# A change to a kernel

A Trainium2 kernel in raw Bass. Each change is traced through the code before it is run; then its result is given, and at the end why.

## The inputs

From the reference program:

~~~python
D_MODEL = 1024
BATCH = 1
SEQ = 256
DEPTH = 2
HEAD_DIM = 64
DIFF_HEADS = 4
FOX_HEADS = 8
DIFF_QK_WIDTH = 2 * DIFF_HEADS * HEAD_DIM
DIFF_V_WIDTH = DIFF_HEADS * 2 * HEAD_DIM
FOX_WIDTH = FOX_HEADS * HEAD_DIM
ROT_DIM = HEAD_DIM // 4
ROPE_THETA = 500000.0
Q_BLOCK = 128
N_GROUPS = 4
EXPERTS_PER_GROUP = 8
EXPERT_FF = 512
TOP_K_INNER = 2
EPS = 1e-6
SPLIT_SIZES = (DIFF_QK_WIDTH, DIFF_QK_WIDTH, DIFF_V_WIDTH, FOX_WIDTH, FOX_WIDTH, FOX_WIDTH, FOX_HEADS, 2 * D_MODEL)
IN_COLS = sum(SPLIT_SIZES)
kernel_name = "hybrid_diffattn_fox_hmoe_block"
_drawn_inputs = setup_inputs
def setup_inputs(seed: int = 0) -> dict:
    key = jax.random.key(seed)
    ks = jax.random.split(key, 26)
    f32 = jnp.float32
    L, D, d = DEPTH, D_MODEL, HEAD_DIM
    G, E, F = N_GROUPS, EXPERTS_PER_GROUP, EXPERT_FF
    def nrm(k, shape, scale):
        return jax.random.normal(k, shape, f32) * scale
    def gain(k, shape):
        return 1.0 + 0.05 * jax.random.normal(k, shape, f32)
    return {
        "x": jax.random.normal(ks[0], (BATCH, SEQ, D), f32),
        "positions": jnp.broadcast_to(jnp.arange(SEQ, dtype=jnp.int32), (BATCH, SEQ)),
        "ln1_g": gain(ks[1], (L, D)),
        "w_in": nrm(ks[2], (L, D, IN_COLS), D ** -0.5),
        "b_forget": 2.0 + 0.5 * jax.random.normal(ks[3], (L, FOX_HEADS), f32),
        "q_norm_diff_g": gain(ks[4], (L, d)),
        "k_norm_diff_g": gain(ks[5], (L, d)),
        "lam_q1": nrm(ks[6], (L, d), 0.1),
        "lam_k1": nrm(ks[7], (L, d), 0.1),
        "lam_q2": nrm(ks[8], (L, d), 0.1),
        "lam_k2": nrm(ks[9], (L, d), 0.1),
        "subln_g": gain(ks[10], (L, 2 * d)),
        "q_norm_fox_g": gain(ks[11], (L, d)),
        "k_norm_fox_g": gain(ks[12], (L, d)),
        "w_diff_out": nrm(ks[13], (L, DIFF_V_WIDTH, D), DIFF_V_WIDTH ** -0.5),
        "w_fox_out": nrm(ks[14], (L, FOX_WIDTH, D), FOX_WIDTH ** -0.5),
        "w_o": nrm(ks[15], (L, D, D), D ** -0.5),
        "ln2_g": gain(ks[16], (L, D)),
        "w_router_group": nrm(ks[17], (L, D, G), D ** -0.5),
        "b_router_group": nrm(ks[18], (L, G), 0.01),
        "w_router_expert": nrm(ks[19], (L, D, G * E), D ** -0.5),
        "b_router_expert": nrm(ks[20], (L, G * E), 0.01),
        "w_exp_gate": nrm(ks[21], (L, G, E, D, F), D ** -0.5),
        "w_exp_up": nrm(ks[22], (L, G, E, D, F), D ** -0.5),
        "w_exp_down": nrm(ks[23], (L, G, E, F, D), F ** -0.5),
    }
def setup_inputs(seed=0):
    import zlib
    import numpy as np
    out = dict(_drawn_inputs(seed))
    spreads = {}
    factors = {'lam_q2': 2.729, 'b_router_group': 3.937, 'b_router_expert': 3.041}
    for name, (base, spread) in spreads.items():
        noise = np.random.default_rng([zlib.crc32(name.encode()), seed]).standard_normal(out[name].shape)
        drawn = base * np.exp(spread * noise) if base else spread * noise
        out[name] = __import__('jax').numpy.asarray(drawn.astype(out[name].dtype))
    for name, factor in factors.items():
        out[name] = (out[name] * factor).astype(out[name].dtype)
    return out
~~~

## The kernel

This version passes the check below. Parts that the changes do not touch are left out, as marked.

~~~python
import math
from contextlib import ExitStack
import numpy as np
import concourse.bass as bass
from concourse import mybir
ALU = mybir.AluOpType
ACT = mybir.ActivationFunctionType
F32 = mybir.dt.float32
F32R = mybir.dt.float32r
I32 = mybir.dt.int32
AX = mybir.AxisListType
P = 128
D = 1024
T = 256
TT = T // P
L = 2
HD = 64
# ... lines 18 to 26 left out
G, EG = 4, 8
E = G * EG
FF = 512
KF = FF // P
NP = E // 2
CAP = 64
SCALE = HD ** -0.5
NEG = -1.0e30
SLOTS = 6
CHUNK = 4096
FZ = 6 * 512
AUG = HD + 2
FRONT = 14
DIFF_OUT, FOX_OUT, W_O = 10, 11, 12
# ... lines 41 to 50 stand in the diff
STATS = [1, 1] + 4 * [TT * 8] + [TT * DIFF] + [1, 1]
NORM1, QK0, SUBLN, NORM2 = 0, 2, 6, 7
def last_unit(s):
    if s < 0 or s >= MAPS:
        return None
    if s < 2 * DIFF:
        return s // 2 if s % 2 else None
    return DIFF + s - 2 * DIFF
def map_of_unit(u):
# ... lines 60 to 70 stand in the diff
                 lam_k2, subln_g, q_norm_fox_g, k_norm_fox_g, w_diff_out, w_fox_out, w_o, ln2_g, w_router_group,
                 b_router_group, w_router_expert, b_router_expert, w_exp_gate, w_exp_up, w_exp_down, out):
    with ExitStack() as ctx:
        def sb(name, shape, dt=F32):
# ... lines 75 to 80 left out
        ring, ring_split = sb_and_split("ring", [P, SLOTS, CHUNK])
# ... lines 82 to 103 left out
        extra = [vq[:, 0:CHUNK], gT[:, :, :].rearrange("p c t -> p (c t)")]
# ... lines 105 to 111 left out
        pick = carve(3584, TT * P).rearrange("p (t s) -> p t s", t=TT)
# ... lines 113 to 121 left out
        slot_no = sb("slot_no", [P, CAP])
# ... lines 123 to 128 left out
        lam_v = sb("lam_v", [P, 4, L, HD])
        lam_p = sb("lam_p", [P, 2, L, HD])
        lam_s = sb("lam_s", [P, 2, L])
# ... lines 132 to 136 left out
        br = sb("br", [P, L, G + E])
        w_route = sb("w_route", [P, L, KD, G + E])
# ... lines 139 to 156 left out
        lg = sb("lg", [P, TT, G + E])
# ... lines 158 to 167 left out
        gate = sb("gate", [P, TT, E])
        gate_over = sb("gate_over", [P, TT, E])
        place = sb("place", [P, TT, E])
        cnt = sb("cnt", [P, 1])
        flags = sb("flags", [1, 2], I32)
        flag_f = sb("flag_f", [1, 3])
        ps = ctx.enter_context(nc.psum_tensor("ps", [P, 8, 512], F32))
        slot_full = [sem(f"slot_full{i}") for i in range(SLOTS)]
# ... lines 176 to 180 left out
        lam_sums, lam_exp, angles_ready, sincos_ready = sem("lam_sums"), sem("lam_exp"), sem("angles_ready"), sem("sincos_ready")
# ... lines 182 to 184 left out
        fz_psum, fz_bent, fz_ln, logf_ready = sem("fz_psum"), sem("fz_bent"), sem("fz_ln"), sem("logf_ready")
# ... lines 186 to 205 left out
        ANGLES, ROWS, PARAMS, LATE = TT + 4, 3, 2 * L + 4, 4
        ov_passed = sem("ov_passed")
        extra_full = [sem(f"extra_full{i}") for i in range(EXTRA)]
        x_final, out_stored = sem("x_final"), sem("out_stored")
# ... lines 210 to 221 stand in the diff
            return memory[:, s, :].rearrange("p (c n) -> p c n", c=KF)
        def part_of(memory, s, q, n):
            return memory[:, s, CHUNK // QUARTERS * q:CHUNK // QUARTERS * (q + n)]
        def front_used(l, n):
# ... lines 226 to 229 left out
            if n < W_O:
                return y_psum, l * KD + 4 * (n - 9)
            return wo_psum, l * 4 + (n - W_O + 3)
        def pair_used(r, i):
            return (gu_psum, 4 * r + (i + 1)) if i < 4 else (down_psum, 2 * r + (i - 3))
        def of_layer(w, l):
            return w[bass.ds(l, 1)]
        block = ctx.enter_context(nc.Block())
        @block.sync
        def _(sp):
            cols = [0, 512, 3 * 512, 4 * 512, 2 * 512, 5 * 512] + [FZ + FOX + 512 * j for j in range(4)]
            def load(dst, src, landed):
                sp.dma_start(dst, src).then_inc(landed, 16)
            def to_all(a):
                flat = a.rearrange("l n -> (l n)").unsqueeze(0)
                return flat.broadcast_to([P, flat.shape[1]]).rearrange("p (l n) -> p l n", l=L)
            def first_params():
                for t in range(TT):
                    load(pos_i[:, t:t + 1], positions[:, P * t:P * (t + 1)].rearrange("b p -> p b"), angles_in)
                for i, g in enumerate((lam_q1, lam_k1, lam_q2, lam_k2)):
                    load(lam_v[:, i, :, :], to_all(g), angles_in)
# ... lines 251 to 261 left out
            def router_params():
                load(br[:, :, 0:G], to_all(b_router_group), late_in)
                load(br[:, :, G:G + E], to_all(b_router_expert), late_in)
                load(w_route[:, :, :, 0:G].rearrange("p l c n -> p (l c) n"),
                     w_router_group.rearrange("l (c p) n -> p (l c) n", p=P), late_in)
                load(w_route[:, :, :, G:G + E].rearrange("p l c n -> p (l c) n"),
                     w_router_expert.rearrange("l (c p) n -> p (l c) n", p=P), late_in)
            def front(l, first):
                for n in range(FRONT):
                    held = [m for m in range(n) if SLOT_OF[m] == SLOT_OF[n]]
# ... lines 272 to 278 stand in the diff
                    elif n < W_O:
                        dst = by_f(SLOT_OF[n])
                        src = of_layer([w_diff_out, w_fox_out][n - 10], l).rearrange("a (c p) n -> p (a c) n", p=P)
                    else:
                        h = 512 * (n - W_O)
                        src = of_layer(w_o, l)[:, :, h:h + 512].rearrange("a (c p) n -> p (a c) n", p=P)
                    sp.dma_start(dst, src).then_inc(slot_full[SLOT_OF[n]], 16)
# ... lines 286 to 289 left out
            def experts(l):
                def pair_chunk(p, i):
                    w = [w_exp_gate, w_exp_up, w_exp_down][i // 2][bass.ds(l * E + 2 * p, 2)]
                    if i < 4:
# ... lines 294 to 314 stand in the diff
                        sp.wait_ge(*pair_used(l * NP + p - 1, i))
                        pair_chunk(p, i)
                most = sp.value_load(flags[0:1, 0:1], min_val=0, max_val=T)
                before = sp.value_load(flags[0:1, 1:2], min_val=0, max_val=L)
                with sp.If(most > CAP):
                    def load_expert(e):
                        for i in range(3):
                            w = [w_exp_gate, w_exp_up, w_exp_down][i]
                            src = w[bass.ds(l * E + e, 1)].rearrange("a (c p) n -> p (a c) n", p=P)
                            sp.dma_start(by_k(i) if i < 2 else by_f(i), src).then_inc(ov_loaded, 16)
                    sp.wait_ge(down_psum, l * (2 * NP) + 2 * NP)
                    load_expert(0)
                    with sp.Fori(1, E) as e:
                        sp.wait_ge(ov_down, before * (4 * E) + 4 * e)
                        load_expert(e)
                    sp.wait_ge(ov_down, before * (4 * E) + 4 * E)
                    sp.sem_inc(ov_passed, 1)
            first_params()
            front(0, True)
            with sp.Fori(0, L - 1) as l:
# ... lines 335 to 337 left out
            sp.wait_ge(x_final, 1)
            sp.dma_start(out.rearrange("b (t p) d -> p (b t) d", p=P), xr[:, :, :]).then_inc(out_stored, 16)
            sp.wait_ge(out_stored, 16)
        @block.gpsimd
        def _(pool):
            pool.memset(ident[:, :], 0.0)
            pool.memset(tri[:, :], 1.0)
            pool.memset(tri_strict[:, :], 1.0)
            pool.memset(ones[:, :], 1.0)
            pool.memset(mask[:, :], 0.0)
            pool.memset(minus_half[:, :], -0.5)
# ... lines 349 to 355 stand in the diff
                               pattern=[[-1, P]], channel_multiplier=1)
            pool.affine_select(out=tri[:, :], in_=tri[:, :], compare_op=ALU.is_ge, fill=0.0, base=0,
                               pattern=[[1, P]], channel_multiplier=-1)
            pool.affine_select(out=tri_strict[:, :], in_=tri_strict[:, :], compare_op=ALU.is_gt, fill=0.0, base=0,
                               pattern=[[1, P]], channel_multiplier=-1)
            for at in (0, 2 * P):
                last = pool.affine_select(out=mask[:, at:at + P], in_=mask[:, at:at + P], compare_op=ALU.is_ge,
# ... lines 363 to 365 left out
            with pool.Fori(0, L) as l:
                for k, n in enumerate(STATS):
                    pool.wait_ge(meansq_ready, l * len(STATS) + k + 1)
                    pool.tensor_tensor(meansq_eps[:, k, 0:n], meansq[:, k, 0:n], eps[:, 0:n], ALU.add)
                    pool.drain()
                    pool.tensor_tensor(rstd[:, k, 0:n], meansq_eps[:, k, 0:n], minus_half[:, 0:n],
# ... lines 372 to 383 stand in the diff
                    if q == 0:
                        act.wait_ge(*front_full(l, n))
                        before = [m for m in range(n) if HI_SLOT[m] == HI_SLOT[n]]
                        if before:
                            act.wait_ge(*front_used(l, before[-1]))
                        elif n == W_O:
                            act.wait_ge(*front_used(l, 9))
# ... lines 391 to 403 stand in the diff
                               ACT.Copy).then_inc(fz_w_hi, 1)
                split_hi(1, 0, 2)
                split_hi(1, 2, 2)
                for j in range(6):
                    for t in range(TT):
                        act.wait_ge(tok_psum, l * 12 + 2 * j + t + 1)
                        src = ps[:, t, :]
                        if j < 2:
                            dst = qk_diff[:, j, t, :]
                        elif j < 4:
                            dst, src = qk_fox[:, j - 2, t, :, 0:HD], src.rearrange("p (m d) -> p m d", m=8)
                        else:
                            dst = val[:, t, 512 * (j - 4):512 * (j - 3)]
                        act.activation(dst, src, ACT.Copy).then_inc(tok_sb, 1)
                    if j < 5:
                        split_hi(j + 2, 0, 2)
                        split_hi(j + 2, 2, 2)
                    if j == 1:
                        act.wait_ge(fz_bent, l + 1)
                        act.activation(fz_e[:, :], fz_n[:, :], ACT.Exp)
# ... lines 424 to 429 left out
                for s in range(MAPS + 2):
                    if s < MAPS:
                        buf = rows[:, s % 4, :]
                        act.wait_ge(max_ready, l * MAPS + s + 1)
                        act.activation(buf[:, 0:P], buf[:, 0:P], ACT.Exp, bias=neg_max[:, s, 0:1],
                                       accum_out=row_sum[:, s, 0:1])
                        act.activation(buf[:, P:3 * P], buf[:, P:3 * P], ACT.Exp, bias=neg_max[:, s, 1:2],
# ... lines 437 to 450 left out
                    if s in HI_STEP:
                        split_hi(*HI_STEP[s])
                split_hi(W_O, 0, 2)
# ... lines 454 to 457 left out
                split_hi(W_O, 2, 2)
                for b in range(4):
# ... lines 460 to 462 left out
                    if b >= 2:
                        split_hi(W_O + 1, 2 * (b - 2), 2)
# ... lines 465 to 471 left out
                act.activation(pg[:, :, :], pg[:, :, :], ACT.Exp)
                act.activation(pe_[:, :, :], pe_[:, :, :], ACT.Exp).then_inc(route_exp, 1)
# ... lines 474 to 481 left out
                with act.Fori(0, NP) as p:
                    pair(l * NP + p)
                most = act.value_load(flags[0:1, 0:1], min_val=0, max_val=T)
                before = act.value_load(flags[0:1, 1:2], min_val=0, max_val=L)
                with act.If(most > CAP):
                    with act.Fori(0, E) as e:
                        for f in range(KF):
                            act.wait_ge(ov_gu, before * (4 * E) + 4 * e + (f + 1))
                            act.activation(over_act[:, f, :], ps[:, f, 0:T], ACT.Silu).then_inc(ov_silu, 1)
        @block.vector
        def _(dve):
            done = dve.drain
# ... lines 494 to 499 stand in the diff
                dve.tensor_scalar(angle[:, 0, t, :], freq[:, :], pos_f[:, t:t + 1], None, ALU.mult)
            done()
            big = 12582912.0
            dve.tensor_scalar(turns[:, 0, :, :], angle[:, 0, :, :], 1.0 / (2 * math.pi), big, ALU.mult, ALU.add)
            dve.tensor_scalar(turns[:, 1, :, :], angle[:, 0, :, :], 1.0 / (2 * math.pi), 0.25, ALU.mult, ALU.add)
            done()
            dve.tensor_scalar(turns[:, 1, :, :], turns[:, 1, :, :], big, None, ALU.add)
            done()
            dve.tensor_scalar(turns[:, :, :, :], turns[:, :, :, :], -big, None, ALU.add)
# ... lines 509 to 514 left out
            parts.append(float(np.float32(rest)))
            for part in parts:
                dve.scalar_tensor_tensor(out=angle[:, :, :, :].rearrange("p a t j -> p (a t j)"),
                                         in0=turns[:, :, :, :].rearrange("p a t j -> p (a t j)"), scalar=-part,
                                         in1=angle[:, :, :, :].rearrange("p a t j -> p (a t j)"),
                                         op0=ALU.mult, op1=ALU.add)
                done()
            dve.tensor_scalar(angle[:, 1, :, :], angle[:, 1, :, :], math.pi / 2, None, ALU.add)
# ... lines 523 to 532 stand in the diff
            for l in range(L):
                dve.tensor_scalar(sub_gain[:, l:l + 1], gains[:, 2 * L * KD + l:2 * L * KD + l + 1],
                                  1.0 - lam_init(l), None, ALU.mult)
            done()
            for l in range(L):
                dve.tensor_scalar(neg_lam[:, l:l + 1], neg_lam[:, l:l + 1], -lam_init(l), None, ALU.add)
# ... lines 539 to 541 left out
            with dve.Fori(0, L) as l:
                def square_mean(k, t):
                    dve.tensor_tensor_reduce(out=hn[:, t, :], in0=xr[:, t, :], in1=xr[:, t, :], scale=1.0 / D, scalar=0.0,
                                             op0=ALU.mult, op1=ALU.add,
# ... lines 546 to 549 left out
                def split_lo(n, q, quarters):
                    dve.wait_ge(w_hi, l * SPLITS + (QUARTERS * n + q + quarters))
                    dve.tensor_tensor(part_of(ring_split, SLOT_OF[n], q, quarters), part_of(ring, SLOT_OF[n], q, quarters),
                                      part_of(ring_split, HI_SLOT[n], q, quarters).bitcast(F32),
                                      ALU.subtract).then_inc(w_lo, quarters)
                dve.tensor_copy(sub_gain_now[:, :], sub_gain[:, bass.ds(l, 1)])
                for t in range(TT):
# ... lines 557 to 562 stand in the diff
                        last = dve.scalar_tensor_tensor(out=h_lo[:, c, :], in0=ps[:, b, (c % 2) * T:(c % 2 + 1) * T],
# ... lines 564 to 571 stand in the diff
                                  w_fz_hi[:, :, :].bitcast(F32), ALU.subtract).then_inc(fz_w_lo, 1)
                split_lo(1, 0, 2)
                split_lo(1, 2, 2)
                def forget_bent():
                    dve.wait_ge(fz_psum, l + 1)
                    dve.tensor_scalar(fz_z[:, :], ps[0:FOX, 7, 0:T], bf[:, bass.ds(l, 1)], None, ALU.add)
# ... lines 578 to 582 left out
                def forget_log():
                    dve.wait_ge(fz_ln, l + 1)
                    dve.tensor_tensor(fz_n[:, :], fz_z[:, :], fz_e[:, :], ALU.subtract).then_inc(logf_ready, 1)
                for j in range(4):
# ... lines 587 to 596 left out
                                                 op0=ALU.mult, op1=ALU.mult)
                    done()
                    k = QK0 + j
                    dve.tensor_reduce(meansq[:, k, :], squares.rearrange("p (m d) -> p m d", d=HD), AX.X,
# ... lines 601 to 606 stand in the diff
                        dve.tensor_tensor(heads[t], heads[t], scale, ALU.mult)
                    done()
                    gain = qk_gain[:, j, bass.ds(l, 1), :].broadcast_to([P, 8, HD])
                    for t in range(TT):
                        last = dve.tensor_tensor(heads[t], heads[t], gain, ALU.mult)
                    if j < 2:
                        done()
                        for t in range(TT):
                            sin, cos = [sincos[:, i, t:t + 1, :].broadcast_to([P, 8, HALF]) for i in range(2)]
# ... lines 616 to 621 left out
                        for t in range(TT):
                            a, b = heads[t][:, :, 0:HALF], heads[t][:, :, HALF:ROT]
                            dve.tensor_tensor(a, rot[:, 0, t], rot[:, 1, t], ALU.subtract)
                            last = dve.tensor_tensor(b, rot[:, 2, t], rot[:, 3, t], ALU.add)
# ... lines 626 to 629 left out
                            dve.tensor_scalar(qk_fox[:, 0, t, :, HD], cum, 1.0 / SCALE, None, ALU.mult)
                            dve.memset(qk_fox[:, 0, t, :, HD + 1], 1.0)
                            dve.memset(qk_fox[:, 1, t, :, HD], 1.0)
                            last = dve.tensor_scalar(qk_fox[:, 1, t, :, HD + 1], cum, -1.0 / SCALE, None, ALU.mult)
# ... lines 634 to 641 stand in the diff
                                        ps[:, 7, T:T + TT * FOX]).then_inc(logf_sb, 1)
                split_lo(6, 0, 2)
                split_lo(6, 2, 2)
                for b in range(4):
# ... lines 646 to 657 left out
                for s in range(MAPS + 2):
                    if s < MAPS:
# ... lines 660 to 664 left out
                        dve.scalar_tensor_tensor(out=buf, in0=ps[:, 2 + s % 2, 0:3 * P], scalar=SCALE,
                                                 in1=mask[:, :], op0=ALU.mult, op1=ALU.add)
                        done()
                        dve.tensor_reduce(neg_max[:, s, 0:1], buf[:, 0:P], AX.X, ALU.max, negate=True)
                        dve.tensor_reduce(neg_max[:, s, 1:2], buf[:, P:3 * P], AX.X, ALU.max,
                                          negate=True).then_inc(max_ready, 1)
                    u = last_unit(s - 1)
                    if u is not None:
                        dve.wait_ge(exp_done, l * MAPS + s)
                        if u < DIFF:
# ... lines 675 to 677 left out
                            dve.tensor_scalar(row_inv[:, m2, :], row_inv[:, m2, :], neg_lam[:, bass.ds(l, 1)], None,
# ... lines 679 to 683 left out
                            for q, (a, b) in enumerate(((0, P), (P, 3 * P))):
                                last = dve.scalar_tensor_tensor(
                                    out=rows[:, m2 % 4, a:b], in0=rows[:, m2 % 4, a:b], scalar=row_inv[:, m2, q:q + 1],
                                    in1=rows[:, m1 % 4, a:b], op0=ALU.mult, op1=ALU.add)
# ... lines 688 to 691 left out
                    if u is not None:
# ... lines 693 to 697 left out
                        else:
                            m = u - DIFF
                            dve.tensor_tensor(hn[:, :, 512 + HD * m:512 + HD * (m + 1)],
                                              ps[:, 6 + u % 2, 0:128].rearrange("p (t d) -> p t d", t=TT),
                                              row_inv[:, s - 2, :].unsqueeze(2).broadcast_to([P, TT, HD]),
                                              ALU.mult).then_inc(pv_sb, 1)
                    if s == 10:
# ... lines 705 to 709 left out
                        dve.tensor_reduce(meansq[:, SUBLN, 0:TT * DIFF],
                                          sub_squares.rearrange("p t (h d) -> p (t h) d", h=DIFF), AX.X,
                                          ALU.add).then_inc(meansq_ready, 1)
                    if s == 12:
                        dve.wait_ge(rstd_ready, l * len(STATS) + SUBLN + 1)
                        for t in range(TT):
                            o = hn[:, t, 0:512].rearrange("p (h d) -> p h d", h=DIFF)
                            sc = rstd[:, SUBLN, DIFF * t:DIFF * (t + 1)].unsqueeze(2).broadcast_to([P, DIFF, 2 * HD])
                            last = dve.tensor_tensor(o, o, sc, ALU.mult)
                        last.then_inc(subln_ready, 1)
                    if s in LO_STEP:
                        split_lo(*LO_STEP[s])
# ... lines 722 to 724 left out
                def gated(branch, b):
                    g = gT[:, KD * branch + 2 * b:KD * branch + 2 * b + 2, :].rearrange("p c t -> p (c t)")
                    dve.wait_ge(y_psum, l * KD + (4 * branch + b + 1))
                    dve.scalar_tensor_tensor(out=g, in0=g, scalar=1.0, in1=ps[:, 4 + b if branch else DIFF_BANK[b], :],
                                             op0=ALU.add, op1=ALU.mult)
                def merged_low(b):
                    dve.wait_ge(merged_hi_ready, l * 4 + b + 1)
                    dve.tensor_tensor(merged_lo[:, 2 * b:2 * b + 2, :], gT[:, 2 * b:2 * b + 2, :],
                                      merged_hi[:, 2 * b:2 * b + 2, :].bitcast(F32),
                                      ALU.subtract).then_inc(merged_lo_ready, 1)
                for s in range(MAPS + 2, max(LO_STEP) + 1):
# ... lines 736 to 744 stand in the diff
                    gated(1, b)
                    done()
                    dve.tensor_tensor(gT[:, 2 * b:2 * b + 2, :], gT[:, 2 * b:2 * b + 2, :],
                                      gT[:, KD + 2 * b:KD + 2 * b + 2, :], ALU.add).then_inc(sum_ready, 1)
# ... lines 749 to 751 left out
                split_lo(W_O + 1, 0, 2)
                split_lo(W_O + 1, 2, 2)
                def residual(t, h):
                    dve.wait_ge(wo_psum, l * 4 + 2 * t + h + 1)
                    xh = xr[:, t, 512 * h:512 * (h + 1)]
                    dve.scalar_tensor_tensor(out=xh, in0=ps[:, 4 + 2 * t + h, :], scalar=0.5, in1=xh, op0=ALU.mult,
                                             op1=ALU.add)
                def transposed(t):
                    g2 = gains[:, bass.ds(l * KD + L * KD, KD // 2)].unsqueeze(2).broadcast_to([P, KD // 2, P])
# ... lines 761 to 775 left out
                for t in range(TT):
                    dve.tensor_tensor(lg[:, t, :], ps[:, 4 + t, 0:G + E],
                                      br[:, bass.ds(l, 1), :].rearrange("p a n -> p (a n)"), ALU.add)
                done()
                def bc(a, n):
                    return a.broadcast_to([P, TT, n])
                def first_of(onehot, score, best, n):
                    for t in range(TT):
                        dve.scalar_tensor_tensor(out=rk[:, t, 0:n], in0=score[:, t], scalar=best[:, t, :],
                                                 in1=rank_w[:, 0:n], op0=ALU.is_equal, op1=ALU.mult)
                    done()
                    dve.tensor_reduce(r1[:, :, 3:4], rk[:, :, 0:n], AX.X, ALU.max)
                    done()
                    dve.tensor_tensor(onehot, rk[:, :, 0:n], bc(r1[:, :, 3:4], n), ALU.is_equal)
                    done()
                dve.tensor_reduce(r1[:, :, 0:1], lg[:, :, 0:G], AX.X, ALU.max)
# ... lines 792 to 794 left out
                for t in range(TT):
                    dve.tensor_tensor(gsel[:, t], lg[:, t, G:G + E].rearrange("p (g e) -> p e g", g=G),
                                      ohg[:, t:t + 1, :].broadcast_to([P, EG, G]), ALU.mult)
                done()
                dve.tensor_reduce(lg_e[:, :, :], gsel[:, :, :, :], AX.X, ALU.add)
                done()
                dve.tensor_reduce(r1[:, :, 1:2], lg_e[:, :, :], AX.X, ALU.max)
# ... lines 802 to 804 left out
                dve.scalar_tensor_tensor(out=gsel[:, :, :, 0], in0=oh1[:, :, :], scalar=NEG, in1=lg_e[:, :, :],
                                         op0=ALU.mult, op1=ALU.add)
                done()
                dve.tensor_reduce(r1[:, :, 2:3], gsel[:, :, :, 0], AX.X, ALU.max)
                done()
                first_of(oh2[:, :, :], gsel[:, :, :, 0], r1[:, :, 2:3], EG)
                dve.tensor_tensor(oh1[:, :, :], oh1[:, :, :], oh2[:, :, :], ALU.add)
                done()
                for t in range(TT):
                    last = dve.tensor_tensor(chosen[:, t], ohg[:, t, :].unsqueeze(2).broadcast_to([P, G, EG]),
                                             oh1[:, t:t + 1, :].broadcast_to([P, G, EG]), ALU.mult)
                last.then_inc(chosen_ready, 1)
                dve.wait_ge(route_exp, l + 1)
                dve.tensor_reduce(r1[:, :, 0:1], pg[:, :, :], AX.X, ALU.add)
                dve.tensor_reduce(r1[:, :, 1:2], pe_[:, :, :], AX.X, ALU.add)
# ... lines 820 to 826 left out
                dve.tensor_reduce(r1[:, :, 2:3], pe_[:, :, :], AX.X, ALU.add)
# ... lines 828 to 834 left out
                for t in range(TT):
                    dve.tensor_tensor(gate[:, t, :].rearrange("p (g e) -> p g e", g=G), chosen[:, t],
                                      pe_[:, t:t + 1, :].broadcast_to([P, G, EG]), ALU.mult)
                dve.wait_ge(pos_psum, l + 1)
# ... lines 839 to 860 stand in the diff
                        for e in range(2):
                            last = dve.tensor_scalar(pick_gate[:, t, CAP * e:CAP * (e + 1)], slot_no[:, :],
                                                     place[:, t, bass.ds(2 * p + e, 1)],
                                                     gate[:, t, bass.ds(2 * p + e, 1)], ALU.is_equal, ALU.mult)
                    last.then_inc(pg_ready, 1)
                def gathered(r):
                    g2 = gains[:, bass.ds(l * KD + L * KD, KD)].unsqueeze(2).broadcast_to([P, KD, P])
# ... lines 868 to 879 left out
                def add_pair(r):
                    for g in range(4):
# ... lines 882 to 884 left out
                        dve.tensor_tensor(xh, xh, ps[:, 6 + h, :], ALU.add).then_inc(comb_added, 1)
                def pair(p, first, last):
                    r = l * NP + p
# ... lines 888 to 890 left out
                        add_pair(r - 1)
                    hidden(r)
                    spread_out(r)
                    if not last:
# ... lines 895 to 901 stand in the diff
                    pair(p, False, False)
                pair(NP - 1, False, True)
                add_pair(l * NP + NP - 1)
                most = dve.value_load(flags[0:1, 0:1], min_val=0, max_val=T)
                before = dve.value_load(flags[0:1, 1:2], min_val=0, max_val=L)
                with dve.If(most > CAP):
                    with dve.Fori(0, E) as e:
                        for f in range(KF):
                            dve.wait_ge(ov_silu, before * (4 * E) + 4 * e + (f + 1))
                            dve.tensor_tensor(over_hid[:, f, :], over_act[:, f, :], ps[:, f, T:2 * T],
                                              ALU.mult).then_inc(ov_hid, 1)
                        for g in range(4):
                            t, h = g // 2, g % 2
                            dve.wait_ge(ov_down, before * (4 * E) + 4 * e + (g + 1))
                            xh = xr[:, t, 512 * h:512 * (h + 1)]
                            dve.scalar_tensor_tensor(out=xh, in0=ps[:, 4 + g, :],
                                                     scalar=gate_over[:, t, bass.ds(e, 1)], in1=xh, op0=ALU.mult,
                                                     op1=ALU.add).then_inc(ov_added, 1)
# ... lines 920 to 922 left out
        def _(pe):
            mm = nc.tensor.matmul
            def group(out_ap, pairs):
                for i, (a, b) in enumerate(pairs):
                    last = mm(out_ap, a, b, start=(i == 0), stop=(i == len(pairs) - 1))
# ... lines 928 to 941 left out
            with pe.Fori(0, L) as l:
# ... lines 943 to 950 left out
                def chunk(n, columns, by=by_k):
                    hi, lo = by(HI_SLOT[n], ring_split), by(SLOT_OF[n], ring_split)
# ... lines 953 to 958 left out
                def project(j, also=None):
                    def before(c):
                        if j == 0 and c % 2 == 0:
                            pe.wait_ge(h_lo_ready, l * 4 + (c // 2 + 1))
                        if c % 4 == 0:
                            split_done(j, 2 + c // 2)
                    for t in range(TT):
                        if also and t == TT - 1:
                            pe.wait_ge(also, l + 1)
                        if j >= 1:
                            pe.wait_ge(tok_sb, l * 12 + 2 * (j - 1) + t + 1)
                        group3(ps[:, t, :], list(zip(h_tile(t), chunk(j, slice(0, 512)))),
                               before if t == 0 else None).then_inc(tok_psum, 1)
                project(0)
                pe.wait_ge(fz_w_lo, l + 1)
# ... lines 974 to 990 stand in the diff
                        for t in range(TT):
                            last = nc.tensor.transpose(ps[:, 2 + b, T * k + P * t:T * k + P * (t + 1)],
                                                       qk_diff[:, k, t, P * b:P * (b + 1)], ident[:, :])
                    last.then_inc(qkT_psum, 1)
                project(5)
# ... lines 996 to 1091 left out
                def router_logits(t):
                    pe.wait_ge(hT_act, l * 2 + t + 1)
                    pe.wait_ge(hT_dve, l * 2 + t + 1)
                    last = group(ps[:, 4 + t, 0:G + E],
                                 [(hT[:, c, P * t:P * (t + 1)],
                                   w_route[:, bass.ds(l, 1), c, :].rearrange("p a n -> p (a n)")) for c in range(KD)])
                    if t == TT - 1:
                        last.then_inc(logits_psum, 1)
                for g in range(4):
                    t, h = g // 2, g % 2
                    def before(c):
                        if h == 0 and c % 2 == 0:
                            pe.wait_ge(merged_lo_ready, l * 4 + (c // 2 + 1))
                        if c % 4 == 0:
                            split_done(W_O + h, 2 + c // 2)
                    m = [(merged_hi[:, c, P * t:P * (t + 1)], merged_lo[:, c, P * t:P * (t + 1)]) for c in range(KD)]
                    group3(ps[:, 4 + g, :], list(zip(m, chunk(W_O + h, slice(0, 512)))),
# ... lines 1109 to 1117 left out
                group(ps[:, 6, 0:E], [(tri_strict[:, :], ch[0])])
                group(ps[:, 6, E:2 * E], [(ones[:, :], ch[0]), (tri_strict[:, :], ch[1])])
                group(ps[:, 6, 2 * E:3 * E], [(ones[:, :], ch[0]), (ones[:, :], ch[1])]).then_inc(pos_psum, 1)
                def gather(r):
                    pe.wait_ge(pick_ready, r + 1)
                    for c in range(KD):
                        last = group(ps[:, c // 4, P * (c % 4):P * (c % 4 + 1)],
                                     [(hn[:, t, P * c:P * (c + 1)], pick[:, t, :]) for t in range(TT)])
                        if c % 4 == 3:
                            last.then_inc(gather_psum, 1)
                def both(bank, parts):
                    for i, (a, b) in enumerate(parts):
                        for e in range(2):
                            half = slice(CAP * e, CAP * (e + 1))
                            last = mm(ps[half, bank, :], a[:, half], b[e], start=(i == 0), stop=(i == len(parts) - 1))
                        yield i, last
                def pair(p, first, last):
                    r = l * NP + p
                    if first:
# ... lines 1137 to 1143 stand in the diff
                        pe.wait_ge(*pair_full(l, p, 2 * i))
                        ws = weights(2 * i) + weights(2 * i + 1)
                        for c, done_c in both(2 + i, [(xg[:, 2 * (c % 4) + c // 4, :], ws[c]) for c in range(KD)]):
                            if c == 3:
# ... lines 1148 to 1162 left out
                    pe.wait_ge(hidT_sb, r + 1)
                    for h in range(2):
                        pe.wait_ge(*pair_full(l, p, 4 + h))
                        for f, done_f in both(4 + h, [(hidT[:, f, :], weights(4 + h)[f]) for f in range(KF)]):
# ... lines 1167 to 1173 stand in the diff
                    for g in range(4):
                        t, h = g // 2, g % 2
                        if g >= 2:
                            pe.wait_ge(comb_added, 4 * r + (g - 1))
# ... lines 1178 to 1181 left out
                with pe.Fori(2, NP - 1) as p:
                    pair(p, False, False)
                pair(NP - 1, False, True)
                combine(l * NP + NP - 1, NP)
                most = pe.value_load(flags[0:1, 0:1], min_val=0, max_val=T)
                before = pe.value_load(flags[0:1, 1:2], min_val=0, max_val=L)
                with pe.If(most > CAP):
                    def over(e, first):
                        n = before * (4 * E) + 4 * e
                        pe.wait_ge(ov_loaded, before * (48 * E) + 48 * e + 48)
# ... lines 1192 to 1197 left out
                        if first:
                            pe.wait_ge(comb_added, l * (4 * NP) + 4 * NP)
# ... lines 1200 to 1207 left out
                    with pe.Fori(1, E) as e:
# ... lines 1209 to 1230 left out
~~~

## The check

Each version is built for the chip and then run in the instruction-level simulator with its race detector on. The run must end, and the outputs must be finite and agree with the reference within bounds. A version can fail by a data race, a semaphore race, a deadlock, NaN or inf, wrong values, a read of memory that it has not written, or a refusal by the build. The simulator fills memory that was never written with NaN and refuses most reads of bytes that still belong to an earlier tile.

## Change 1, to the kernel above

~~~diff
--- before.py
+++ after.py
@@ -41,10 +41,10 @@
 SLOT_OF = [(n + 2) % 3 for n in range(FRONT)]
 HI_SLOT = [4 + n % 2 for n in range(W_O)] + [3, 4]
 HT_SLOT = 3
-PAIR_SLOT = [1, 5, 2, 3, 0, 4]
+PAIR_SLOT = [[1, 5, 2, 3, 0, 4], [0, 4, 1, 5, 2, 3]]
 EXTRA = 2
 FRONT_FILLS = [SLOT_OF.count(s) for s in range(SLOTS)]
-LAYER_FILLS = [FRONT_FILLS[s] + NP - (s in PAIR_SLOT[:EXTRA]) for s in range(SLOTS)]
+LAYER_FILLS = [FRONT_FILLS[s] + NP - (s in PAIR_SLOT[1][:EXTRA]) for s in range(SLOTS)]
 QUARTERS = 4
 SPLITS = FRONT * QUARTERS
 DIFF_BANK = [2, 3, 0, 1]
@@ -60,11 +60,12 @@
     return 2 * u + 1 if u < DIFF else 2 * DIFF + u - DIFF
 HI_STEP = {0: (7, 0, 2), 1: (7, 2, 2)}
 LO_STEP = {}
-for _n in range(8, W_O):
+for _n in range(8, 11):
     _a = 4 * (_n - 7)
     HI_STEP.update({_a - 1: (_n, 0, 2), _a: (_n, 2, 1), _a + 1: (_n, 3, 1)})
     LO_STEP.update({_a: (_n, 0, 1), _a + 1: (_n, 1, 2), _a + 2: (_n, 3, 1)})
-LO_STEP.update({1: (7, 0, 2), 2: (7, 2, 2)})
+HI_STEP.update({16: (11, 0, 2), 17: (11, 2, 2)})
+LO_STEP.update({1: (7, 0, 2), 2: (7, 2, 2), 17: (11, 0, 2), 18: (11, 2, 2)})
 def lam_init(l):
     return 0.8 - 0.6 * math.exp(-0.3 * l)
 def hybrid_trunk(nc, x, positions, ln1_g, w_in, b_forget, q_norm_diff_g, k_norm_diff_g, lam_q1, lam_k1, lam_q2,
@@ -210,12 +211,16 @@
         def front_full(l, n):
             s = SLOT_OF[n]
             return slot_full[s], (l * LAYER_FILLS[s] + SLOT_OF[:n + 1].count(s)) * 16
+        def is_pair(p, n):
+            return isinstance(p, int) and p == n
+        def pair_slot(p, i):
+            return PAIR_SLOT[0 if is_pair(p, 0) else 1][i]
         def pair_full(l, p, i):
-            if i < EXTRA and isinstance(p, int) and p == 1:
+            if is_pair(p, 1) and i < EXTRA:
                 return extra_full[i], (l + 1) * 16
-            s = PAIR_SLOT[i]
-            passed = 0 if i >= EXTRA or (isinstance(p, int) and p == 0) else 1
-            return slot_full[s], (l * LAYER_FILLS[s] + p + (FRONT_FILLS[s] + 1 - passed)) * 16
+            s = pair_slot(p, i)
+            missed = 1 if i < EXTRA and not is_pair(p, 0) else 0
+            return slot_full[s], (l * LAYER_FILLS[s] + p + (FRONT_FILLS[s] + 1 - missed)) * 16
         def by_k(s, memory=ring):
             return memory[:, s, :].rearrange("p (c n) -> p c n", c=KD)
         def by_f(s, memory=ring):
@@ -272,7 +277,7 @@
                     if held:
                         sp.wait_ge(*front_used(l, held[-1]))
                     elif not first:
-                        sp.wait_ge(*pair_used(l * NP - 1, PAIR_SLOT.index(SLOT_OF[n])))
+                        sp.wait_ge(*pair_used(l * NP - 1, PAIR_SLOT[1].index(SLOT_OF[n])))
                     dst = by_k(SLOT_OF[n])
                     if n < 10:
                         src = of_layer(w_in, l)[:, :, cols[n]:cols[n] + 512].rearrange("a (c p) n -> p (a c) n", p=P)
@@ -294,21 +299,22 @@
                         src = w.rearrange("a (c k p) n -> p k (a c) n", k=2, p=P)[:, i % 2]
                     else:
                         src = w[:, :, 512 * (i % 2):512 * (i % 2 + 1)].rearrange("a (c p) n -> p (a c) n", p=P)
-                    first_extra = isinstance(p, int) and p == 1 and i < EXTRA
-                    dst = extra[i] if first_extra else ring[:, PAIR_SLOT[i], :]
+                    first_extra = is_pair(p, 1) and i < EXTRA
+                    dst = extra[i] if first_extra else ring[:, pair_slot(p, i), :]
                     sp.dma_start(dst.rearrange("p (c n) -> p c n", c=8), src).then_inc(
-                        extra_full[i] if first_extra else slot_full[PAIR_SLOT[i]], 16)
+                        extra_full[i] if first_extra else slot_full[pair_slot(p, i)], 16)
                 for i in range(6):
-                    held = [m for m in range(FRONT) if PAIR_SLOT[i] in (SLOT_OF[m], HI_SLOT[m])]
+                    held = [m for m in range(FRONT) if pair_slot(0, i) in (SLOT_OF[m], HI_SLOT[m])]
                     sp.wait_ge(*front_used(l, held[-1]))
                     pair_chunk(0, i)
                 for i in range(EXTRA):
                     pair_chunk(1, i)
                 for i in range(EXTRA, 6):
-                    sp.wait_ge(*pair_used(l * NP, i))
+                    sp.wait_ge(*pair_used(l * NP, PAIR_SLOT[0].index(pair_slot(1, i))))
                     pair_chunk(1, i)
                 for i in range(6):
-                    sp.wait_ge(*pair_used(l * NP + (0 if i < EXTRA else 1), i))
+                    sp.wait_ge(*(pair_used(l * NP, PAIR_SLOT[0].index(pair_slot(2, i))) if i < EXTRA
+                                 else pair_used(l * NP + 1, i)))
                     pair_chunk(2, i)
                 with sp.Fori(3, NP) as p:
                     for i in range(6):
@@ -349,7 +355,7 @@
             pool.memset(eps[:, :], EPS)
             for j in range(HALF):
                 pool.memset(freq[:, j:j + 1], float(np.float32(THETA) ** np.float32(-2.0 * j / ROT)))
-            pool.iota(slot_no[:, :], [[1, CAP]], 0, 0, allow_small_or_imprecise_dtypes=True)
+            pool.iota(slot_no[:, :], [[1, CAP]], 1, 0, allow_small_or_imprecise_dtypes=True)
             pool.iota(rank_w[:, :], [[-1, EG]], EG, 0, allow_small_or_imprecise_dtypes=True)
             pool.drain()
             pool.affine_select(out=ident[:, :], in_=ident[:, :], compare_op=ALU.not_equal, fill=1.0, base=0,
@@ -372,12 +378,12 @@
                                        ALU.pow).then_inc(rstd_ready, 1)
         @block.scalar
         def _(act):
+            act.wait_ge(lam_sums, 1)
+            act.activation(lam_s[:, :, :], lam_s[:, :, :], ACT.Exp).then_inc(lam_exp, 1)
             act.wait_ge(gains_psum, 1)
             act.activation(gains[:, :], ps[:, 0, 0:2 * L * KD + L], ACT.Copy).then_inc(gains_sb, 1)
             act.wait_ge(angles_ready, 1)
             act.activation(sincos[:, :, :, :], angle[:, :, :, :], ACT.Sin).then_inc(sincos_ready, 1)
-            act.wait_ge(lam_sums, 1)
-            act.activation(lam_s[:, :, :], lam_s[:, :, :], ACT.Exp).then_inc(lam_exp, 1)
             act.drain()
             with act.Fori(0, L) as l:
                 def split_hi(n, q, quarters):
@@ -391,13 +397,13 @@
                     act.activation(part_of(ring_split, HI_SLOT[n], q, quarters), part_of(ring, SLOT_OF[n], q, quarters),
                                    ACT.Copy).then_inc(w_hi, quarters)
                 split_hi(0, 0, 2)
-                split_hi(0, 2, 2)
                 for b in range(4):
                     act.wait_ge(hT_psum, l * 8 + b + 1)
                     for c in (2 * b, 2 * b + 1):
                         last = act.activation(h_hi[:, c, :], ps[:, b, (c % 2) * T:(c % 2 + 1) * T], ACT.Copy,
                                               scale=gains[:, bass.ds(l * KD + c, 1)])
                     last.then_inc(h_hi_ready, 1)
+                split_hi(0, 2, 2)
                 act.activation(gain2_now[:, :], gains[:, bass.ds(l * KD + L * KD, KD)], ACT.Copy)
                 act.wait_ge(params_in, 16 * PARAMS)
                 act.activation(w_fz_hi[:, :, :], w_fz[:, bass.ds(l, 1), :, :].rearrange("p a c n -> p (a c) n"),
@@ -494,6 +500,10 @@
             dve.memset(flag_f[:, :], 0.0)
             dve.wait_ge(consts_made, 1)
             dve.wait_ge(angles_in, 16 * ANGLES)
+            dve.tensor_tensor(lam_p[:, 0, :, :], lam_v[:, 0, :, :], lam_v[:, 1, :, :], ALU.mult)
+            dve.tensor_tensor(lam_p[:, 1, :, :], lam_v[:, 2, :, :], lam_v[:, 3, :, :], ALU.mult)
+            done()
+            dve.tensor_reduce(lam_s[:, :, :], lam_p[:, :, :, :], AX.X, ALU.add).then_inc(lam_sums, 1)
             dve.tensor_copy(pos_f[:, :], pos_i[:, :])
             done()
             for t in range(TT):
@@ -523,10 +533,6 @@
             done()
             dve.tensor_scalar(angle[:, :, :, :], angle[:, :, :, :], 3.1415925, -3.1415925, ALU.min,
                               ALU.max).then_inc(angles_ready, 1)
-            dve.tensor_tensor(lam_p[:, 0, :, :], lam_v[:, 0, :, :], lam_v[:, 1, :, :], ALU.mult)
-            dve.tensor_tensor(lam_p[:, 1, :, :], lam_v[:, 2, :, :], lam_v[:, 3, :, :], ALU.mult)
-            done()
-            dve.tensor_reduce(lam_s[:, :, :], lam_p[:, :, :, :], AX.X, ALU.add).then_inc(lam_sums, 1)
             dve.wait_ge(lam_exp, 1)
             dve.tensor_tensor(neg_lam[:, :], lam_s[:, 1, :], lam_s[:, 0, :], ALU.subtract)
             dve.wait_ge(gains_sb, 1)
@@ -557,6 +563,7 @@
                     square_mean(NORM1, t)
                 for t in range(TT):
                     normed(NORM1, t)
+                split_lo(0, 0, 2)
                 for b in range(4):
                     dve.wait_ge(h_hi_ready, l * 4 + b + 1)
                     for c in (2 * b, 2 * b + 1):
@@ -564,8 +571,6 @@
                                                         scalar=gains[:, bass.ds(l * KD + c, 1)],
                                                         in1=h_hi[:, c, :].bitcast(F32), op0=ALU.mult, op1=ALU.subtract)
                     last.then_inc(h_lo_ready, 1)
-                    if b == 0:
-                        split_lo(0, 0, 2)
                 split_lo(0, 2, 2)
                 dve.wait_ge(fz_w_hi, l + 1)
                 dve.tensor_tensor(w_fz_lo[:, :, :], w_fz[:, bass.ds(l, 1), :, :].rearrange("p a c n -> p (a c) n"),
@@ -601,6 +606,8 @@
                                       ALU.add).then_inc(meansq_ready, 1)
                     split_lo(j + 2, 0, 2)
                     split_lo(j + 2, 2, 2)
+                    if j == 1:
+                        forget_log()
                     dve.wait_ge(rstd_ready, l * len(STATS) + k + 1)
                     for t in range(TT):
                         scale = rstd[:, k, 8 * t:8 * (t + 1)].unsqueeze(2).broadcast_to([P, 8, HD])
@@ -634,8 +641,6 @@
                     last.then_inc(qk_ready, 1)
                     if j == 0:
                         forget_bent()
-                    if j == 1:
-                        forget_log()
                     if j == 2:
                         dve.wait_ge(logfT_psum, l + 1)
                         dve.tensor_copy(log_f[:, :, :].rearrange("p t m -> p (t m)"),
@@ -736,9 +741,9 @@
                     split_lo(*LO_STEP[s])
                 for b in range(3):
                     gated(0, b)
-                split_lo(W_O, 0, 2)
                 head_low(2)
                 head_low(3)
+                split_lo(W_O, 0, 2)
                 gated(0, 3)
                 split_lo(W_O, 2, 2)
                 for b in range(4):
@@ -839,22 +844,13 @@
                 flat = chosen[:, :, :, :].rearrange("p t g e -> p t (g e)")
                 dve.scalar_tensor_tensor(out=place[:, :, :], in0=ps[:, 6, 0:TT * E].rearrange("p (t e) -> p t e", t=TT),
                                          scalar=1.0, in1=flat, op0=ALU.add, op1=ALU.mult)
-                dve.tensor_reduce(cnt[:, :], ps[:, 6, TT * E:TT * E + E], AX.X, ALU.max)
-                done()
-                dve.tensor_scalar(place[:, :, :], place[:, :, :], -1.0, None, ALU.add)
-                dve.tensor_copy(flag_f[:, 0:1], cnt[0:1, :])
-                dve.tensor_scalar(flag_f[:, 2:3], cnt[0:1, :], float(CAP), None, ALU.is_gt)
-                done()
-                dve.tensor_copy(flags[:, :], flag_f[:, 0:2])
-                dve.scalar_tensor_tensor(out=gate_over[:, :, :], in0=place[:, :, :], scalar=float(CAP),
-                                         in1=gate[:, :, :], op0=ALU.is_ge, op1=ALU.mult)
-                done()
-                dve.tensor_tensor(flag_f[:, 1:2], flag_f[:, 1:2], flag_f[:, 2:3], ALU.add)
+                done()
                 def make_pick(p):
+                    pairs = place[:, :, bass.ds(2 * p, 2)].unsqueeze(3).broadcast_to([P, TT, 2, CAP])
                     for t in range(TT):
-                        for e in range(2):
-                            last = dve.tensor_scalar(pick[:, t, CAP * e:CAP * (e + 1)], slot_no[:, :],
-                                                     place[:, t, bass.ds(2 * p + e, 1)], None, ALU.is_equal)
+                        last = dve.tensor_tensor(pick[:, t, :].rearrange("p (e s) -> p e s", e=2),
+                                                 slot_no[:, :].unsqueeze(1).broadcast_to([P, 2, CAP]), pairs[:, t],
+                                                 ALU.is_equal)
                     last.then_inc(pick_ready, 1)
                 def make_pick_gate(p):
                     for t in range(TT):
@@ -895,7 +891,17 @@
                         make_pick_gate(p + 1)
                         gathered(r + 1)
                 make_pick(0)
+                dve.tensor_reduce(cnt[:, :], ps[:, 6, TT * E:TT * E + E], AX.X, ALU.max)
                 make_pick_gate(0)
+                done()
+                dve.tensor_copy(flag_f[:, 0:1], cnt[0:1, :])
+                dve.tensor_scalar(flag_f[:, 2:3], cnt[0:1, :], float(CAP), None, ALU.is_gt)
+                dve.scalar_tensor_tensor(out=gate_over[:, :, :], in0=place[:, :, :], scalar=float(CAP),
+                                         in1=gate[:, :, :], op0=ALU.is_gt, op1=ALU.mult)
+                done()
+                dve.tensor_copy(flags[:, :], flag_f[:, 0:2])
+                done()
+                dve.tensor_tensor(flag_f[:, 1:2], flag_f[:, 1:2], flag_f[:, 2:3], ALU.add)
                 gathered(l * NP)
                 pair(0, True, False)
                 with dve.Fori(1, NP - 1) as p:
@@ -974,17 +980,17 @@
                 group3(ps[0:FOX, 7, 0:T], [((w_fz_hi[:, c, :], w_fz_lo[:, c, :]), (h_hi[:, c, :], h_lo[:, c, :]))
                                            for c in range(KD)]).then_inc(fz_psum, 1)
                 project(1)
-                project(2, logf_ready)
+                project(2)
+                project(3, logf_ready)
                 for t in range(TT):
                     last = nc.tensor.transpose(ps[:, 7, T + FOX * t:T + FOX * (t + 1)], fz_n[:, P * t:P * (t + 1)],
                                                ident[0:FOX, 0:FOX])
                 last.then_inc(logfT_psum, 1)
-                project(3)
+                project(4)
                 pe.wait_ge(logf_sb, l + 1)
                 group(ps[:, 7, CUM:CUM + FOX], [(tri[:, :], log_f[:, 0, :])])
                 group(ps[:, 7, CUM + FOX:CUM + 2 * FOX],
                       [(ones[:, :], log_f[:, 0, :]), (tri[:, :], log_f[:, 1, :])]).then_inc(cum_psum, 1)
-                project(4)
                 pe.wait_ge(qk_ready, l * 4 + 2)
                 for b in range(4):
                     for k in range(2):
@@ -1137,7 +1143,7 @@
                         gather(r)
                     pe.wait_ge(gather_sb, 2 * r + 2)
                     def weights(i):
-                        w = extra[i] if i < EXTRA and isinstance(p, int) and p == 1 else ring[:, PAIR_SLOT[i], :]
+                        w = extra[i] if i < EXTRA and is_pair(p, 1) else ring[:, pair_slot(p, i), :]
                         w = w.rearrange("p (a c n) -> p a c n", a=2, c=4)
                         return [[w[:, e, c, :] for e in range(2)] for c in range(4)]
                     for i in range(2):
@@ -1167,7 +1173,7 @@
                             pass
                         done_f.then_inc(down_psum, 1)
                 def combine(r, after):
-                    if not (isinstance(after, int) and after == 1):
+                    if not is_pair(after, 1):
                         pe.wait_ge(comb_added, 4 * r)
                     pe.wait_ge(down_sb, 2 * r + 2)
                     pe.wait_ge(spread_sb, r + 1)
~~~

### Trace

1. The hunks in order.
- `PAIR_SLOT` becomes two rows, and `LAYER_FILLS` drops one fill for slots 0 and 4 instead of 1 and 5.
- `HI_STEP`/`LO_STEP`: chunk 11 splits at steps 16, 17 and 17, 18.
- `is_pair`, `pair_slot` and `pair_full` are new or rewritten; the front's, loader's and PE's slots follow them.
- `slot_no` starts at 1.
- Lambda sums and Exp move earlier (`lam_s`, `lam_sums`, `lam_exp`).
- `split_hi(0, 2, 2)` moves after the `h_hi` loop, and `split_lo(0, 0, 2)` before the `h_lo` loop.
- `forget_log` moves inside j=1; `split_lo(W_O, 0, 2)` moves after two `head_low` calls.
- `place` keeps its +1, `make_pick` becomes one broadcast `tensor_tensor` per t, and count and flags come later.
- PE: `logf_ready` is waited in project(3), and project(4) precedes the cumulative sum.

2. Slot fills. `SLOT_OF` is 2,0,1,2,0,1,2,0,1,2,0,1,2,0, so `FRONT_FILLS` is 5,4,5,0,0,0. Pair 0 fills all six slots through row 0. Pair 1 puts chunks 0 and 1 in `extra` and chunks 2 to 5 in slots 1,5,2,3. Pairs 2 to 15 use 0,4,1,5,2,3. Slot 0 therefore gets 5+1+14=20 fills and slot 4 gets 15; slot 1 gets 4+16=20 and slot 5 gets 16. `LAYER_FILLS` gives 20,20,21,16,15,16. Slot 2 has 5+16=21 and slot 3 has 16. All agree.

3. Full waits. Pair 0, chunk 4, slot 0: (0+5+1)*16, the sixth fill. Pair 1, chunk 2, slot 1: (1+4+1)*16, the sixth fill, after four front fills and pair 0. Pair 2, chunk 0, slot 0, `missed` 1: (2+5+1-1)*16, the seventh. Pair 15, slot 4: (15+0+1-1)*16, the fifteenth. Layer 1 adds `LAYER_FILLS`. A register p makes `is_pair` false, hence row 1, right inside `pe.Fori(2, NP - 1)` and `sp.Fori(3, NP)`; integer 15 also takes row 1. Loader and PE `weights` use the same functions.

4. Does a load overwrite weights still in use? Pair 1 chunks 2..5 enter slots 1,5,2,3, at indices 0,1,2,3 of row 0, so the waits are `gu_psum` 1..4, pair 0's consumers of those slots. Pair 2 chunks 0,1 enter slots 0,4, indices 4,5, so `down_psum` 1 and 2. Chunks 2..5 wait on pair 1's same index, and those slots coincide. From p=3 the previous pair has the same mapping. The SP queue has no cycle: pair 2's `down_psum` waits need only pair 0, loaded already. At most one fill per slot semaphore is in flight, so the completion-sharing warning in the Trainium skill's DMA page is respected.

5. Layer boundary. Front n=0,1,2 enters slots 2,0,1, at row 1 indices 4,0,2. `pair_used(l * NP - 1, ...)` gives `down_psum` 2r+1, `gu_psum` 4r+1 and `gu_psum` 4r+3. Pair 15 held exactly those chunks. Slot 4, which `split_hi(0, ...)` writes with no slot wait of its own, now holds chunk 1 of pair 15, a gate chunk. Its `front_full(l, 0)` follows SP's wait for `down_psum` 2r+1, a later matmul on PE than every gate and up matmul; the Trainium skill's TensorE page says matmuls complete in program order. Slot 4 is free. Slot 5 now holds chunk 3, before the same wait. Slot 3 holds chunk 5; its next split write, W_O, waits `front_used(l, 9)` of the new layer, long after. What uses `HT_SLOT` is left out, but pair 0 enters slot 3 under the same wait as before and pair 1 enters after pair 0's `gu_psum` 4. The overflow loads use slots 0..2 after all of `down_psum`, unchanged.

6. Chunk 11 split. ScalarE steps 16 and 17 each add 2 to `w_hi`. DVE step 17 waits 4*11+0+2=46, reached at step 16; step 18 waits 48, reached at 17. `LO_STEP` still has 18 for the tail `range(MAPS + 2, max(LO_STEP) + 1)`, with MAPS 16. Chunk 10 keeps high steps 11..13 and low steps 12..14, so no key collides. The first two low quarters are still complete at step 17 and the last at 18, so the whole chunk's completion is not pushed later by a step.

7. Lambda. `angles_in` at 16*6 covers two position loads and four `lam_v` loads, so the products read landed data. `done()` separates the products from the reduce. ScalarE waits `lam_sums` before Exp, and DVE waits `lam_exp` before `neg_lam`. DVE needs no `gains_sb` before its sums, so ScalarE's reversed order makes no cycle.

8. Normalisation start. DVE emits `normed`, then waits `w_hi` 2, supplied by ScalarE's first `split_hi`. ScalarE's `h_hi` loop needs only PE's transposes of what `normed` already made. ScalarE then raises `w_hi` to 4, wanted only after DVE's `h_lo` loop. PE project(0) waits low quarters 2 and 4 and `h_lo_ready` 1..4, none needing anything of PE after its transposes, which stand before project(0). Bank 0 is rewritten after `h_lo_ready` 1, after both its readers.

9. Could the forget path now lock? DVE at j=1 does `split_lo(3)`, then waits `fz_ln`. ScalarE reaches that after its j=1 copies and `split_hi(3)`, and its `fz_bent` came from DVE's j=0 end. It closes. PE project(3) needs low chunk 3 and `logf_ready`, both from DVE j=1. `logfT_psum` follows, and DVE waits for it only at the end of j=2, after `split_lo(4)`. project(4) needs low chunk 4 and ScalarE's token copies, so it does not wait on the log copy. The cumulative sum then waits `logf_sb`; its reader must come after j=2, at j=3, past `split_lo(5)`. Bank 7 passes alternately through `fz_psum`, `logf_ready`, `logfT_psum`, `logf_sb` and `cum_psum`.

10. `split_lo(W_O, 0, 2)` after `head_low(2)` and `(3)`: the body of `head_low` is left out. The moved split writes slot 2 and supplies PE's later W_O matmuls; printed lines show no y-projection needing it. `w_lo` still rises in chunk order.

11. Routing values. `place` is (position+1)*chosen: 0 for unchosen, 1..64 for slots, above 64 for overflow. `slot_no` is 1..64, so matches are those of the old -1 form, in `pick_gate` too. `gate_over` uses `is_gt` 64, equal to the former position >= 64. `done()` covers both `place` and the earlier `gate` write before use.

12. `make_pick` shapes. `place[:, :, ds(2p,2)]` is [P,2,2], `unsqueeze(3)` and broadcast give [P,2,2,64], and `[:, t]` gives [P,2,64]. The slot operand is [P,1,64] broadcast to [P,2,64] and the output [P,(e s)] opens to [P,2,64]. Expert e meets column 2p+e. Partitions stay in dim 0 and both SBUF inputs start in the same quadrant.

13. Count read late. Is bank 6 overwritten before `cnt` reads it? `pick_ready` frees PE only for gather into banks 0 and 1. PE then waits `gather_sb` 2r+2, which needs DVE's `gathered(l * NP)`, after several `done()` calls past the reduce. Any combine into bank 6 is later still. The flags copy is followed by `done()` before `gathered`, so every engine's `value_load`, placed after all pairs, is ordered through `gather_sb` and PE. `flag_f[1]` is incremented after the copy and a drain, so `before` keeps the old count.

14. Weighing: no fault was found. The riskiest new access is the `cnt` reduce of bank 6 after `pick_ready`; `pe.wait_ge(gather_sb, 2 * r + 2)` closes it. Next is the slot remap, closed by `PAIR_SLOT[0].index(...)` and the matching fill totals. The remaining uncertainty lies in the omitted bodies around the heads and gathered copies. The forecast is a pass.

Verdict before the run: it passes the check (chance of passing: 90 in 100).

### Result

The version passed the check.

## Why change 1 passed

A near version failed with a data race:

~~~text
RaceCondition: Single-core race (core 0)
READ(cnt) without proper synchronization with prior op WRITE(cnt) which is DVE instruction #309, but this READ is only synchronized with DVE instructions through #306.
Prior Instruction I-1847 : DVE TensorReduce out=[dt.float32@cnt_set:[[1, 128], [1, 1]]] in=[dt.float32@ps_set+3136:[[4096, 128], [1, 32]]] op=AluOpType.max axis=AxisListType.X 
Current Instruction I-1852 : DVE TensorCopy out=[dt.float32@flag_f_set:[[3, 1], [1, 1]]] in=[dt.float32@cnt_set:[[1, 1], [1, 1]]] 
~~~

From that version to this one:

~~~diff
--- before.py
+++ after.py
@@ -894,4 +894,5 @@
                 dve.tensor_reduce(cnt[:, :], ps[:, 6, TT * E:TT * E + E], AX.X, ALU.max)
                 make_pick_gate(0)
+                done()
                 dve.tensor_copy(flag_f[:, 0:1], cnt[0:1, :])
                 dve.tensor_scalar(flag_f[:, 2:3], cnt[0:1, :], float(CAP), None, ALU.is_gt)
~~~

The easiest place to break was the delayed count. `dve.tensor_reduce(cnt[:, :], ...)` now sits between `make_pick(0)` and `make_pick_gate(0)`, and two later operations read `cnt[0:1, :]`: the copy into `flag_f[:, 0:1]` and the `is_gt` into `flag_f[:, 2:3]`. The `done()` after `make_pick_gate(0)`, which is `dve.drain`, orders both.

The near version lacks only that line. Its message names the pair: I-1847, the reduce and DVE instruction #309, against I-1852, the copy into `flag_f`, synchronized only through #306. The four `tensor_scalar` operations of `make_pick_gate(0)` stand between them and do not satisfy the checker. Before the change, a `done()` directly after the reduce did this work.

The rule comes from the message: queue order alone does not cover a same-engine read of a fresh result. The Trainium skill's VectorE page agrees that the automatic flush after each operation does not make such a read safe, and its PSUM page says that an explicit drain waits for the engine to go idle. The VectorE page also says that one intervening DVE operation removed the staleness in the cases it measured, so harm on a chip from the near version is unclear and was not run.

The late read of bank 6 is also safe: `gathered(l * NP)` follows the reduce and later drains, and PE waits `gather_sb` before it goes on to the combine.

The trace in hindsight. The forecast was right. Step 13 decided it for the moved block: it placed the bank 6 read ahead of PE's reuse and counted the drains before `value_load`. It looked at the PSUM side and at `flags`, but never asked which line orders the write of `cnt` before its two readers. That `done()` is covered only by the words "several `done()` calls past the reduce". The slot recount in steps 2 to 5 holds: fills 20, 20, 21, 16, 15, 16.

Step 9's "its reader must come after j=2, at j=3" is a guess about left-out lines, and steps 5 and 10 leave the users of `HT_SLOT` and `head_low` unseen. The pass settles these doubts for the simulator.

To carry over. When a reduce and its consumers on VectorE are moved away from the drain that stood between them, find a wait that covers the write or an explicit `done()` between each new write and its first reader. Other compute operations placed in the gap do not by themselves satisfy the race detector.
